# A change to a kernel

A Trainium2 kernel in raw Bass. Each change is traced through the code before it is run; then its result is given, and at the end why.

## The inputs

From the reference program:

~~~python
D_MODEL = 2048
BATCH = 1
SEQ = 256
DEPTH = 1
CHUNK = 64
N_MEM = 256
NORM_EPS = 1e-6
NEG_INF = -1e30
A_HEADS = 8
A_HEAD_DIM = 128
A_WIDTH = A_HEADS * A_HEAD_DIM
A_LEFT_CHUNKS = 8
A_BAND = (A_LEFT_CHUNKS + 1) * CHUNK
REL_CLIP = 128
B_HEADS = 16
B_HEAD_DIM = 64
B_WIDTH = B_HEADS * B_HEAD_DIM
DECAY_LORA = 64
ICLR_LORA = 64
GN_EPS = 64e-5
C_HEADS = 4
C_HEAD_DIM = 256
C_WIDTH = C_HEADS * C_HEAD_DIM
IN_SPLITS = (A_WIDTH,) * 4 + (B_WIDTH,) * 4 + (DECAY_LORA, ICLR_LORA) + (C_WIDTH,) * 2 + (D_MODEL,) * 3
IN_COLS = sum(IN_SPLITS)
BRANCH_WIDTH = D_MODEL // 2
N_BRANCH = 3
ATTN_HEAD_DIM = 128
ATTN_HEADS = BRANCH_WIDTH // ATTN_HEAD_DIM
ATTN_WIDTH = ATTN_HEADS * ATTN_HEAD_DIM
MOBA_BLOCK = 256
MOBA_TOPK = 3
QUERY_CHUNK = 64
GLA_HEADS = 4
GLA_VAL_DIM = BRANCH_WIDTH // GLA_HEADS
GLA_KEY_DIM = GLA_VAL_DIM // 2
GLA_KEY_WIDTH = GLA_HEADS * GLA_KEY_DIM
GLA_VAL_WIDTH = GLA_HEADS * GLA_VAL_DIM
GLA_GATE_RANK = 16
GLA_GATE_TAU = 16.0
GLA_CHUNK = 64
def setup_inputs(seed=0):
    out = dict(first_inputs(seed))
    for name, value in second_inputs(seed + 1).items():
        if name != "x":
            out[name + "_2"] = value
    return out
def setup_inputs(seed=0):
    import zlib
    import numpy as np
    out = dict(_drawn_inputs(seed))
    spreads = {}
    factors = {'a_q_g': 8.0,
     'a_k_g': 7.344,
     'b_mu_w': 29.662,
     'b_k_k': 62.408,
     'b_ln_b': 6.51,
     'mem_norm_g': 8.0,
     'c_q_g': 8.0,
     'c_k_g': 8.0,
     'gla_b_2': 8.0,
     'gla_norm_w_2': 23.996,
     'norm2_w_2': 4.585,
     'final_norm_w_2': 8.481,
     'a_rel_bias': 3.554,
     'b_k_a': 3.817}
    for name, (base, spread) in spreads.items():
        noise = np.random.default_rng([zlib.crc32(name.encode()), seed]).standard_normal(out[name].shape)
        drawn = base * np.exp(spread * noise) if base else spread * noise
        out[name] = jnp.asarray(drawn.astype(out[name].dtype))
    for name, factor in factors.items():
        out[name] = (out[name] * factor).astype(out[name].dtype)
    return out
~~~

## The kernel

This version passes the check below. Parts that the changes do not touch are left out, as marked.

~~~python
from collections import Counter, namedtuple
from contextlib import ExitStack
import numpy as np
import concourse.bass as bass
from concourse import mybir
ALU = mybir.AluOpType
ACT = mybir.ActivationFunctionType
F32 = mybir.dt.float32
F32R = mybir.dt.float32r
U8 = mybir.dt.uint8
AX = mybir.AxisListType.X
P = 128
T = 256
D = 2048
KD = D // P
# ... lines 16 to 21 left out
UNIT = 1024
RING = 4
LEAD = 3
# ... lines 25 to 33 left out
KINDS = {"wide": (2, 4), "rows": (2, 4), "pair": (2, 4), "trio": (2, 3), "narrow": (4, 1)}
DMAS = {"wide": 1, "rows": 1, "pair": 2, "trio": 2, "narrow": 1}
def plan_stream():
    blocks, phases = [], {}
# ... lines 38 to 77 left out
    units, first = [], []
    for m, b in enumerate(blocks):
        first.append(len(units))
        units.extend((m, u) for u in range(b.kt // KINDS[b.kind][0]))
# ... lines 82 to 90 left out
CROSS = {"norm_g": 0, "merged": 4, "norm1_w_2": 8, "merged_2": 12, "norm2_w_2": 16, "ffn": 20}
def build(nc, dram, out):
    blocks, phases, units, first = plan_stream()
    n_units = len(units)
    landed = []
# ... lines 96 to 99 left out
    with ExitStack() as ctx:
        sem_of = {}
        def sem(name):
            if name not in sem_of:
                sem_of[name] = ctx.enter_context(nc.semaphore(name))
            return sem_of[name]
        def sb(name, shape, dt=F32, where=ctx):
            return where.enter_context(nc.sbuf_tensor(name, shape, dt))
        w_raw = sb("w_raw", [P, RING, UNIT])
        w_hi = sb("w_hi", [P, RING, UNIT], F32R)
        w_lo = sb("w_lo", [P, RING, UNIT], F32R)
        xr = sb("xr", [P, 2, D])
        gain = sb("gain", [P, D])
        stat = sb("stat", [P, 16])
        h_hi = sb("h_hi", [P, KD, T], F32R)
        h_lo = sb("h_lo", [P, KD, T], F32R)
# ... lines 116 to 128 left out
        small = sb("small", [P, 32])
# ... lines 130 to 139 left out
        f_t = sb("f_t", [P, 2, UNIT])
        rel = nc.dram_tensor("rel_scratch", (8, 384), F32, kind="Internal")
        def unit_size(n):
            k, tiles = KINDS[blocks[units[n][0]].kind]
            return k * tiles * P
        def area(kb, *shape):
            at, size = int(kb * 256), int(np.prod(shape))
            assert at + size <= ARENA, (kb, shape)
            v = arena[:, at:at + size]
            if len(shape) == 2:
                v = v.rearrange("p (a b) -> p a b", b=shape[1])
            return v
# ... lines 152 to 163 left out
        ps = ctx.enter_context(nc.psum_tensor("ps", [P, 4, 512], F32))
        psA, psB, psC, psD = (ps[:, b, :] for b in range(4))
        psCD = ps[:, 2:4, :].rearrange("p a b -> p (a b)")
# ... lines 167 to 172 stand in the diff
        r_d, r_rkv = area(46.75, 3, T), area(49.75, 3, T)
        r_sg, r_aa, r_kk, r_sq, r_rs = (area(52.75 + j, T) for j in range(5))
        r_cs, r_e1, r_e2 = (area(57.75 + 1.125 * j, 2, CHUNK + 1) for j in range(3))
        r_at, r_bt, r_kt, r_rt, r_rk = (area(61.25 + j, T) for j in range(5))
        r_cm, r_x, r_xt, r_g, r_ak, r_arb, r_ark, r_vbk = (area(66.25 + 2 * j, 4, P) for j in range(8))
        r_s = area(82.25, 64)
        r_w, r_u = r_sg, r_sq
        r_o, r_dd, r_t, r_o2, r_af = r_kk, r_rs, r_d[:, 0, :], r_d[:, 1, :], r_d[:, 2, :]
        mg, sig, prod = area(32, 2, D), area(48, UNIT), area(52, UNIT)
        att_v = area(56, 2, BW)
        att_s, att_pt, att_t = [area(48, 2, T), area(50, 2, T)], area(52, 2, T), area(54, 2 * T)
        a_bias, a_hankel = [area(64, 2, T), area(66, 2, T)], [area(68, T), area(69, T)]
        ext = area(70, 384)[0:8, :]
        hn_sq, hn_rs = area(64, UNIT), area(68, UNIT)
        c_q, c_z = area(72, KB, T), area(16, KB, T)
        sig_c, sig_3 = area(0, 4 * UNIT), area(56, 4 * UNIT)
        mem_rows = [area(56, D), area(64, D)]
        mem_t = [area(24, UNIT), area(28, UNIT)]
        c_k, c_vraw, c_v = area(24, KB, T), area(56, KB, T), area(64, 2, BW)
        c_sq, c_rs = area(48, UNIT), area(52, UNIT)
        c_bias = area(80, 2, T)
        q_all = area(0, 3 * 2 * UNIT)
        q_q, q_k, q_vraw = area(0, KB, T), area(8, KB, T), area(16, KB, T)
        q_bias, q_dist = [area(32, 2, T), area(34, 2, T)], area(36, 2, T)
        l_q, l_k, l_vraw, l_z = area(24, 4, T), area(28, 4, T), area(64, KB, T), area(72, KB, T)
        l_down, l_up, l_v = area(80, T), area(81, 512), area(56, 2, BW)
# ... lines 199 to 215 left out
        class Seen:
            def __init__(self, eng):
                self.eng, self.n = eng, Counter()
            def need(self, name, k=1):
                self.n[name] += k
                self.eng.wait_ge(sem(name), self.n[name])
            def skip(self, name, k=1):
                self.n[name] += k
        def wait_evacuated(eng, m):
            eng.wait_ge(sem(f"evacuated{m % 2}"), m // 2 + 1)
        def units_of(name):
            m0, body = phases[name]
            return range(first[m0], last_unit(m0 + body - 1) + 1)
        def run(unit, name):
            for n in units_of(name):
                unit(n)
        def filler(unit, names):
            todo = [n for name in names for n in units_of(name)]
            def fill(k=1):
                for _ in range(k):
                    if todo:
                        unit(todo.pop(0))
            fill.drain = lambda: fill(len(todo))
            return fill
        def piece(v, j):
            return v[:, :, 512 * j:512 * j + 512]
        def halves(v):
            return v.rearrange("p (a b) -> p a b", a=2)
        def tiles4(v, j):
            return v[:, 4 * j:4 * j + 4, :].rearrange("p a b -> p (a b)")
        def source(b, u):
            per = KINDS[b.kind][0]
            w = dram[b.weight].rearrange("l (k p) n -> (l k) p n", p=P).rearrange("k p n -> p k n")
            w = w[:, per * u:per * u + per, :]
            if b.kind == "narrow":
                return w[:, :, b.col:b.col + 128]
            if b.kind in ("wide", "rows"):
                return w[:, :, b.col:b.col + 512]
            q, base = KINDS[b.kind][1], {"pair": B_COL, "trio": V_COL}[b.kind]
            return w[:, :, base:base + 1024 * q].rearrange("p k (q c) -> p k q c", q=q)[:, :, :, b.col - base:b.col - base + P]
        @block.sync
        def _(sp):
            x_in = dram["x"].rearrange("b (a p) d -> p (b a) d", p=P)
            for j in range(4):
                sp.dma_start(piece(xr, j), piece(x_in, j)).then_inc(sem(f"x_landed{j}"), 16)
            def load_gain(name):
# ... lines 262 to 267 stand in the diff
                sp.dma_start(rows1[v1[name]:v1[name] + rows, :], src).then_inc(sem("rows_landed"), 16)
            n_dma = len(ROWS1)
            for name, rows in ROWS2:
                at = v2[name]
                if name == "b_mu_w":
                    sp.dma_start(rows2[at:at + 1, 0:64], dram["b_mu_w"]).then_inc(sem("rows_landed"), 16)
                    sp.dma_start(rows2[at:at + 1, 64:128], dram["b_mu_a"]).then_inc(sem("rows_landed"), 16)
# ... lines 275 to 277 left out
                if name == "b_r_k":
                    src = src.rearrange("l h d -> l (h d)")
                src = src.rearrange("l k (r c) -> (l k r) c", c=P) if len(src.shape) == 3 else src.rearrange("l (r c) -> (l r) c", c=P)
# ... lines 281 to 300 stand in the diff
                if name == "lora":
                    continue
                if name in ("o", "o2", "ffn_down"):
                    sp.wait_ge(sem("norm_rows"), 4 * ("o", "o2", "ffn_down").index(name) + 4)
                    load_gain({"o": "norm1_w_2", "o2": "norm2_w_2", "ffn_down": "final_norm_w_2"}[name])
# ... lines 306 to 314 stand in the diff
            def link(ins):
                ins.then_inc(sem("pool_step"), 1)
                seen.need("pool_step")
            pool.memset(ident[:], 0.0)
            link(pool.memset(small[:], 0.0))
            link(pool.memset(small[:, 24:25], EPS))
            link(pool.memset(small[:, 25:26], GN_EPS))
            pool.affine_select(out=ident[:], in_=ident[:], compare_op=ALU.not_equal, fill=1.0, base=0,
                               pattern=[[-1, P]], channel_multiplier=1).then_inc(sem("ident_ready"), 1)
# ... lines 324 to 330 left out
            pool.memset(lora[:, 0:1], 0.0)
            pool.memset(r_cs[:, :, 0:1], 0.0).then_inc(sem("zeros_ready"), 1)
            def mask(dst, *selects):
                work = m_work[:, 0:dst.shape[1]]
# ... lines 335 to 413 left out
        def _(act):
            seen = Seen(act)
            def root(dst, src, eps=EPS):
                at = {EPS: 24, GN_EPS: 25, 0.0: 26}[eps]
                act.activation(dst, src, ACT.Sqrt, bias=small[:, at:at + 1]).then_inc(sem("root_ready"), 1)
            def hi(n):
                slot = n % RING
                if n >= RING:
                    act.wait_ge(sem("unit_used"), n - RING + 1)
                act.wait_ge(sem(f"landed{slot}"), landed[n])
                size = unit_size(n)
                act.activation(w_hi[:, slot, 0:size], w_raw[:, slot, 0:size], ACT.Copy).then_inc(sem("hi_done"), 1)
            def evacuate(m):
                b, g = blocks[m], gp[:, m % 2, :]
                done = sem(f"evacuated{m % 2}")
# ... lines 429 to 432 left out
                tiles = g.rearrange("p (a b) -> p a b", b=T)
                if kind == "lora":
                    act.activation(lora[:, 1:T + 1], g[:, 0:T], ACT.Copy).then_inc(done, 1)
                elif kind == "rwkv":
# ... lines 437 to 440 left out
                    act.activation(raw[:, 3, 1:T + 1], tiles[:, 3, :], ACT.Silu).then_inc(done, 1)
                elif kind == "a_cols":
                    dst = (a_q, a_k, a_vraw, a_z)[a // 2][:, 4 * (a % 2):4 * (a % 2) + 4, :]
                    act.activation(dst, tiles, ACT.Silu if a >= 6 else ACT.Copy).then_inc(done, 1)
                elif kind == "c_cols":
                    dst = (c_q, c_z)[a // 2][:, 4 * (a % 2):4 * (a % 2) + 4, :]
                    act.activation(dst, tiles, ACT.Silu if a >= 2 else ACT.Copy).then_inc(done, 1)
                elif kind == "l_cols":
                    dst = (l_q[:, :, :], l_k[:, :, :], l_vraw[:, 0:4, :], l_vraw[:, 4:8, :], l_z[:, 0:4, :], l_z[:, 4:8, :])[a]
                    act.activation(dst, tiles, ACT.Silu if a >= 4 else ACT.Copy).then_inc(done, 1)
                elif kind == "mem":
                    dst = (c_k, c_vraw)[a // 2][:, 4 * (a % 2):4 * (a % 2) + 4, :]
                    act.activation(dst, tiles, ACT.Copy).then_inc(done, 1)
                elif kind == "gla_down":
                    act.activation(l_down, g[:, 0:T], ACT.Copy).then_inc(done, 1)
                elif kind == "conv":
                    if a >= 2:
                        act.wait_ge(sem("conv_done"), a - 1)
                    act.activation(v_raw[a % 2][:, :, :], tiles[:, 0:3, :], ACT.Copy).then_inc(done, 1)
                elif kind == "gate":
                    wait_evacuated(act, m - 1)
                    act.activation(sig, g, ACT.Sigmoid).then_inc(done, 1)
                elif kind in ("gate_c", "gate_3"):
                    dst = sig_c if kind == "gate_c" else sig_3
                    act.activation(dst[:, a * UNIT:(a + 1) * UNIT], g, ACT.Sigmoid).then_inc(done, 1)
# ... lines 466 to 473 stand in the diff
                m, _ = units[n]
                if n == last_unit(m):
                    evacuate(m)
            def cross_high(dst):
                seen.need("cross_turned")
                act.activation(dst, cross[(seen.n["cross_turned"] - 1) % 2], ACT.Copy).then_inc(sem("cross_hi"), 1)
            def row_sums(j, sq, ready):
                ready(j)
                act_n["sums"] += 1
                if act_n["sums"] > 1:
                    act.wait_ge(sem("row_sums"), act_n["sums"] - 1)
                for a in range(2):
                    ins = act.activation(sq[:, a, :], xr[:, a, 512 * j:512 * j + 512], ACT.Square, scale=D ** -0.5,
                                         accum_out=stat[:, 4 * a + j:4 * a + j + 1])
                ins.then_inc(sem("row_sums"), 1)
            def row_root():
                seen.need("row_mean")
                root(stat[:, 8:10], stat[:, 8:10])
            def block_units(m):
                return range(first[m], last_unit(m) + 1)
            def norm_high(fill, k):
                cross_high(tiles4(h_hi, 0))
                cross_high(tiles4(h_hi, 1))
                fill(k)
# ... lines 498 to 510 stand in the diff
            act_n = Counter()
            def heads_norm(src, size, buf, rs, fill, fills, ready=lambda half: None):
                for half in range(2):
                    ready(half)
                    if act_n["hn"]:
                        act.wait_ge(sem("hn_sq_used"), act_n["hn"])
                    act_n["hn"] += 1
                    act.activation(buf, src[:, 4 * half:4 * half + 4, :].rearrange("p a b -> p (a b)"), ACT.Square,
                                   scale=size ** -0.5).then_inc(sem("hn_sq"), 1)
# ... lines 520 to 525 left out
            def attention(which, n_heads, dt, fill, fills):
                h0 = HEAD0[which]
                for h in range(n_heads + 1):
                    if h < n_heads:
# ... lines 530 to 532 left out
                        for tt in range(2):
                            k = 2 * (g % 2) + tt
                            ins = act.activation(s[:, tt, :], s[:, tt, :], ACT.Exp, bias=small[:, k:k + 1],
                                                 accum_out=small[:, 4 + k:5 + k])
# ... lines 537 to 540 left out
            def split_y(g0, dt):
                seen.need("y_t")
                act.activation(y_hi[:, g0 * dt:g0 * dt + dt, :].rearrange("p a b -> p (a b)"), att_t[:, 0:dt * T],
                               ACT.Copy).then_inc(sem("y_hi"), 1)
            def pair(p, fill):
# ... lines 546 to 555 left out
                for c in range(2):
                    act.activation(r_e1[:, c, :], r_cs[:, c, :], ACT.Exp, bias=small[:, 16 + c:17 + c], scale=-KAPPA)
                    ins = act.activation(r_e2[:, c, :], r_cs[:, c, :], ACT.Exp, bias=small[:, 18 + c:19 + c], scale=KAPPA)
                ins.then_inc(sem("decays"), 1)
                fill(3)
                for l in range(1, LEVELS):
                    act.wait_ge(sem("g_done"), p * (LEVELS - 1) + l)
                    act.activation(one_of_pair(r_g, l, 1), packed(psB, l), ACT.Copy).then_inc(sem("g_read"), 1)
# ... lines 564 to 566 left out
                act.activation(r_o, psB[:, 0:T], ACT.Copy).then_inc(sem("o_read"), 1)
                fill()
                act.wait_ge(sem("dev_ready"), p + 1)
                act.activation(r_sq, r_dd, ACT.Square, scale=1.0 / 8).then_inc(sem("dev_sq"), 1)
                act.wait_ge(sem("var_done"), p + 1)
                root(r_aa, psC[:, T:2 * T], GN_EPS)
# ... lines 573 to 584 stand in the diff
            act.wait_ge(sem("lora_shifted"), 1)
            act.activation(lora_x[0:64, :], lora_x[0:64, :], ACT.Tanh).then_inc(sem("lora_ready"), 1)
            fill.drain()
            for p in range(KB):
                fill = filler(unit, [f"B{p + 1}", f"A{p}"] if p + 1 < KB else [f"A{p}", "gate_b0"])
                pair(p, fill)
                fill.drain()
            fill = filler(unit, ["gate_b"])
# ... lines 593 to 595 left out
            fill = filler(unit, ["C"])
            attention("a", 8, 1, fill, 4)
            fill.drain()
            fill = filler(unit, ["gate_a"])
            fill(8)
            for a in range(2):
                act.wait_ge(sem(f"mem_landed{a}"), 16)
                for q in range(2):
                    if a:
                        act.wait_ge(sem("mem_sums"), q + 1)
                    act.activation(mem_t[q], mem_rows[a][:, q * UNIT:(q + 1) * UNIT], ACT.Square, scale=D ** -0.5,
                                   accum_out=small[:, 20 + 2 * a + q:21 + 2 * a + q]).then_inc(sem("mem_sums"), 1)
# ... lines 608 to 611 left out
            act.wait_ge(sem("unit_used"), first[phases["mem"][0]])
            for q in range(4):
                act.wait_ge(sem("turn_copied"), TURNS["a"] + 2 * q + 2)
                act.activation(tiles4((y_hi, y_lo)[q // 2], q % 2), mem_t[q % 2], ACT.Copy).then_inc(sem("mem_hi"), 1)
# ... lines 616 to 637 left out
            act.activation(l_exp, l_exp, ACT.Exp, scale=-1.0).then_inc(sem("act_step"), 1)
# ... lines 639 to 641 left out
            def decays(h):
                cs = l_cs[:, h * T:(h + 1) * T]
                act.activation(l_e1, cs, ACT.Exp, scale=1.0 / 16)
                act.activation(l_e2, cs, ACT.Exp, scale=-1.0 / 16).then_inc(sem("gla_decays"), 1)
            act.wait_ge(sem("gla_cs"), 1)
            decays(0)
            for h in range(4):
                fill(5)
                act.wait_ge(sem("gla_o"), h + 1)
                act.activation(l_sq[:, :, :].rearrange("p a b -> p (a b)"), psC, ACT.Square, scale=1.0 / 16).then_inc(sem("gla_sq"), 1)
# ... lines 652 to 655 left out
                seen.need("gla_y")
                act.activation(y_hi[:, 2 * h:2 * h + 2, :].rearrange("p a b -> p (a b)"), l_y, ACT.Copy).then_inc(sem("y_hi"), 1)
# ... lines 658 to 661 left out
            run(unit, "gate_2")
            act.wait_ge(sem("unit_used"), last_unit(phases["gate_3"][0] - 1) + 1)
            for q in range(2):
                act.wait_ge(sem("conv_done"), 4 * q + 4)
# ... lines 666 to 687 stand in the diff
            def link(ins):
                ins.then_inc(sem("dve_step"), 1)
                seen.need("dve_step")
            def inverse_root(dst, least=None):
                seen.need("root_ready")
                if least is not None:
                    link(dve.tensor_scalar(dst, dst, least, None, ALU.max))
                link(dve.reciprocal(dst, dst))
            def lo(n):
                slot = n % RING
                dve.wait_ge(sem("hi_done"), n + 1)
                size = unit_size(n)
                dve.tensor_tensor(w_lo[:, slot, 0:size], w_raw[:, slot, 0:size], w_hi[:, slot, 0:size].bitcast(F32), ALU.subtract)\
                    .then_inc(sem("lo_done"), 1)
            def evacuate(m):
                b, g = blocks[m], gp[:, m % 2, :]
                done = sem(f"evacuated{m % 2}")
# ... lines 705 to 707 left out
                if kind == "merge0":
                    wait_evacuated(dve, m - 1)
                    dve.tensor_tensor(piece(mg, a), halves(sig), halves(g), ALU.mult).then_inc(done, 1)
                elif kind in ("merge", "merge_c", "merge_3"):
# ... lines 712 to 716 left out
                    dve.tensor_tensor(prod, gate, g, ALU.mult).then_inc(done, 1)
                    wait_evacuated(dve, m)
                    dve.tensor_tensor(piece(mg, a), piece(mg, a), halves(prod), ALU.add).then_inc(sem("added"), 1)
                elif kind == "residual":
# ... lines 721 to 727 stand in the diff
                        dve.wait_ge(sem("gla_zeros"), 1)
                    raw = v_raw[a % 2]
                    link(dve.tensor_tensor(v_cu[:, 2:T + 2], raw[:, 1, :], raw[:, 2, :], ALU.mult))
# ... lines 731 to 734 left out
            def unit(n):
                if n + LEAD < n_units:
                    lo(n + LEAD)
                m, _ = units[n]
                if n == last_unit(m):
                    if blocks[m].evac in ("merge", "merge_c", "merge_3"):
                        dve.wait_ge(sem("lo_done"), n + LEAD + 1)
                    evacuate(m)
            def block_units(m):
                return range(first[m], last_unit(m) + 1)
            def cross_low(dst, rounded):
                seen.need("cross_hi")
                dve.tensor_tensor(dst, cross[(seen.n["cross_hi"] - 1) % 2], rounded.bitcast(F32), ALU.subtract).then_inc(sem("cross_lo"), 1)
            dve_n = Counter()
            def turn(dsts):
                for dst in dsts:
                    seen.need("turned")
                    dve.tensor_copy(dst, ps[:, (seen.n["turned"] - 1) % 2, :]).then_inc(sem("turn_copied"), 1)
# ... lines 753 to 759 stand in the diff
                                                       gain[:, 512 * j:512 * j + 512], ALU.mult, ALU.mult)
                    ins.then_inc(sem("norm_rows"), 1)
                def low(j):
                    cross_low(tiles4(h_lo, j), tiles4(h_hi, j))
                row_scales()
# ... lines 765 to 770 stand in the diff
                fill(1)
                scaled(2)
                fill(k - 1)
                scaled(3)
# ... lines 775 to 787 stand in the diff
                    for hd in range(4 // per_head):
                        r = rs[:, hd * T:(hd + 1) * T]
                        link(dve.reciprocal(r, r))
                        for t in range(hd * per_head, (hd + 1) * per_head):
                            v = dst[:, 4 * half + t, :]
                            ins = dve.scalar_tensor_tensor(v, v, g2(gain, t % per_head), r, ALU.mult, ALU.mult)
# ... lines 794 to 797 left out
            def attention(which, n_heads, dt, biases, z, fill, fills):
                h0 = HEAD0[which]
                scale = (dt * P) ** -0.5
                def scores(h):
# ... lines 802 to 808 left out
                    dve.scalar_tensor_tensor(s[:, :, :].rearrange("p a b -> p (a b)"), ps[:, 2 + g % 2, :], scale,
# ... lines 810 to 813 left out
                    dve.tensor_scalar(small[:, k:k + 2], small[:, 8 + k:10 + k], -1.0, None, ALU.mult).then_inc(sem("max_ready"), 1)
# ... lines 815 to 843 left out
            def pair(p, fill):
# ... lines 845 to 864 left out
                dve.tensor_scalar(small[:, 18:20], mid, -KAPPA, None, ALU.mult).then_inc(sem("mid_ready"), 1)
# ... lines 866 to 925 left out
                link(dve.tensor_scalar(r_dd, r_dd, g2("b_ln_w", p), g2("b_ln_b", p), ALU.mult, ALU.add))
                link(dve.tensor_tensor(r_dd, r_dd, r_kk, ALU.add))
# ... lines 928 to 937 stand in the diff
            link(dve.tensor_copy(vec2[:, 0:n_rows2], psA[:, P:P + n_rows2]))
            dve.tensor_scalar(one_minus_ka[:], vec2[:, v2["b_k_a"]:v2["b_k_a"] + 8], -1.0, 1.0, ALU.mult, ALU.add)\
# ... lines 940 to 943 left out
            link(dve.tensor_tensor(lora_x, lora[:, 0:T], lora[:, 1:T + 1], ALU.subtract))
            dve.scalar_tensor_tensor(lora_x, lora_x, g2("b_mu_w"), lora[:, 1:T + 1], ALU.mult, ALU.add).then_inc(sem("lora_shifted"), 1)
            fill.drain()
            for p in range(KB):
                fill = filler(unit, [f"B{p + 1}", f"A{p}"] if p + 1 < KB else [f"A{p}", "gate_b0"])
# ... lines 949 to 951 left out
            fill = filler(unit, ["gate_b"])
# ... lines 953 to 956 left out
            fill = filler(unit, ["C"])
# ... lines 958 to 960 left out
            fill = filler(unit, ["gate_a"])
# ... lines 962 to 964 left out
            dve.tensor_tensor(small[:, 28:30], sums[:, :, 0], sums[:, :, 1], ALU.add).then_inc(sem("mem_mean"), 1)
            inverse_root(small[:, 28:30])
            for a in range(2):
                dve.tensor_scalar(mem_rows[a], mem_rows[a], small[:, 28 + a:29 + a], None, ALU.mult).then_inc(sem("mem_scaled"), 1)
# ... lines 969 to 975 left out
            for q in range(4):
                if q >= 2:
                    dve.wait_ge(sem("mem_lo"), q - 1)
                for g in range(2):
                    seen.need("turned")
                    src = ps[:, (seen.n["turned"] - 1) % 2, :]
                    for t in range(2):
                        dst = mem_t[q % 2][:, g * 512 + t * T:g * 512 + (t + 1) * T]
# ... lines 984 to 1047 left out
                fill(3)
            fill.drain()
            run(unit, "gate_2")
# ... lines 1051 to 1059 stand in the diff
                for a in range(2):
                    part = xr[:, a, 512 * j:512 * j + 512]
                    ins = dve.tensor_tensor(part, part, gain[:, 512 * j:512 * j + 512], ALU.mult)
# ... lines 1063 to 1070 stand in the diff
                if m == m1 + 1:
                    seen.need("gain_landed", 16)
                if m > m1:
# ... lines 1074 to 1086 stand in the diff
            tiles_of = lambda v, n: [v[:, k, :] for k in range(n)]
            operands = {"h": (tiles_of(h_hi, KD), tiles_of(h_lo, KD)), "y": (tiles_of(y_hi, KB), tiles_of(y_lo, KB)),
                        "f": (tiles_of(f_hi, KF), tiles_of(f_lo, KF)),
                        "mem": (tiles_of(y_hi, KB) + tiles_of(y_lo, KB), tiles_of(mem_lo, KD))}
            def unit(n, part=None):
                m, u = units[n]
                b, slot, s = blocks[m], n % RING, m % 2
                k_tiles, tiles = KINDS[b.kind]
                x_hi, x_lo = operands[b.operand]
                if part != 1:
                    if u == 0 and m >= 2:
                        wait_evacuated(pe, m - 2)
                    pe.wait_ge(sem("lo_done"), n + 1)
                    if m in operand_ready:
                        name, before, size = operand_ready[m]
                        pe.wait_ge(sem(name), before + (u * k_tiles + k_tiles - 1) // size + 1)
                last_k = b.kt - 1
                half = k_tiles // 2
                for j in {None: range(k_tiles), 0: range(half), 1: range(half, k_tiles)}[part]:
                    k = u * k_tiles + j
                    if b.kind == "rows":
                        wh, wl = (w[:, slot, j * 512:(j + 1) * 512] for w in (w_hi, w_lo))
                        for a in range(2):
                            o = gp[:, s, a * 512:(a + 1) * 512]
                            xh, xl = (x[k][:, a * P:(a + 1) * P] for x in (x_hi, x_lo))
                            pe.matmul(o, xh, wh, start=(k == 0), stop=False)
                            pe.matmul(o, xl, wh, start=False, stop=False)
                            ins = pe.matmul(o, xh, wl, start=False, stop=(k == last_k))
                        continue
                    for c in range(tiles):
                        o = gp[:, s, c * T:(c + 1) * T]
                        at = (j * tiles + c) * P
                        wh, wl = w_hi[:, slot, at:at + P], w_lo[:, slot, at:at + P]
                        pe.matmul(o, wh, x_hi[k], start=(k == 0 and c % 2 == 0), stop=False, skip_group_check=True)
                        pe.matmul(o, wh, x_lo[k], start=False, stop=False, skip_group_check=True)
                        ins = pe.matmul(o, wl, x_hi[k], start=False, stop=(k == last_k), skip_group_check=True)
                if part != 0:
                    ins.then_inc(sem("unit_used"), 1)
            def fill_halves(names):
                todo = [(n, part) for name in names for n in units_of(name) for part in range(2)]
                def fill(k=1):
                    for _ in range(int(2 * k)):
                        if todo:
                            n, part = todo.pop(0)
# ... lines 1131 to 1133 left out
            operand_ready = {
# ... lines 1135 to 1139 left out
                phases["o"][0]: ("cross_lo", CROSS["merged"], 4),
                phases["Q"][0]: ("cross_lo", CROSS["norm1_w_2"], 4),
                phases["up_3"][0]: ("y_lo", KB + 24, 4),
                phases["o2"][0]: ("cross_lo", CROSS["merged_2"], 4),
                phases["ffn"][0]: ("cross_lo", CROSS["norm2_w_2"], 4),
                phases["ffn_down"][0]: ("cross_lo", CROSS["ffn"], 4)}
            def block_units(m):
                return range(first[m], last_unit(m) + 1)
            def turn_rows(e, src):
                if e >= 2:
                    pe.wait_ge(sem("cross_lo"), e - 1)
                for c in range(4):
                    for a in range(2):
                        ins = pe.transpose(cross[e % 2][:, c * T + a * P:c * T + (a + 1) * P], src[:, a, c * P:(c + 1) * P], ident[:])
                ins.then_inc(sem("cross_turned"), 1)
            def norm(name, fill, k):
                e = CROSS[name]
                def turn_scaled(j):
                    pe.wait_ge(sem("norm_rows"), 4 * ("norm_g", "norm1_w_2", "norm2_w_2").index(name) + j + 1)
                    turn_rows(e + j, n_x[j % 2])
                turn_scaled(0)
                turn_scaled(1)
                fill(k)
# ... lines 1163 to 1169 stand in the diff
                        unit(n)
                        if n == first[m] + TURN_AT and m0 < m <= m1:
# ... lines 1172 to 1177 stand in the diff
                        pe.wait_ge(sem("turn_copied"), pe_n["turn"] - 1)
                    bank = ps[:, pe_n["turn"] % 2, :]
                    for j, src in enumerate(tiles):
# ... lines 1181 to 1184 left out
            def heads_norm(per_head, buf, fill, fills):
                for _ in range(2):
                    seen.need("hn_sq")
# ... lines 1188 to 1231 left out
            def pair(p, fill):
# ... lines 1233 to 1245 left out
                cols = slice(p * P, (p + 1) * P)
                if p:
                    pe.wait_ge(sem("y_lo"), p)
                pe.matmul(psA[:, 0:T], w2a2[0:64, cols], lora_x[0:64, :], start=True, stop=True).then_inc(sem("rows_done"), 1)
                fill(0.5)
                seen.need("rows_done")
                pe.matmul(psA[:, T:2 * T], w2a2[64:128, cols], lora_x[64:128, :], start=True, stop=True).then_inc(sem("lora_z"), 1)
# ... lines 1253 to 1342 left out
            pe.wait_ge(sem("ident_ready"), 1)
# ... lines 1344 to 1404 left out
            for h in range(4):
# ... lines 1406 to 1416 left out
                for c in range(3):
                    half = slice(64 * (c % 2), 64 * (c % 2) + 64)
# ... lines 1419 to 1439 left out
                fill(5)
            fill.drain()
# ... lines 1442 to 1455 stand in the diff
                        turn_rows(CROSS["ffn"] + i, halves(f_t[:, 1, :]))
def kernel(**inputs):
# ... lines 1458 to 1465 left out
    out = nc.dram_tensor("out_x", (1, T, D), F32, kind="ExternalOutput").ap()
# ... lines 1467 to 1469 left out
~~~

## The check

Each version is built for the chip and then run in the instruction-level simulator with its race detector on. The run must end, and the outputs must be finite and agree with the reference within bounds. A version can fail by a data race, a semaphore race, a deadlock, NaN or inf, wrong values, a read of memory that it has not written, or a refusal by the build. The simulator fills memory that was never written with NaN and refuses most reads of bytes that still belong to an earlier tile. The race detector takes semaphore waits and drains, with what follows from them, as order. Queue order serves between TensorE's matmuls and transposes, except in the row-tile case below; on another engine it does not order a compute instruction's write after an earlier compute instruction's read, whatever the distance. It also counts as data races, when nothing orders them, two engines on one PSUM bank and 32-partition quadrant, reads included; two matmuls from different row tiles of one tiling mode into one bank and quadrant; and two Pool instructions in which different Q7 cores both read or both write the same 16 partitions, the cores being counted from each operand's start partition. A wait on an engine's compute instruction covers its earlier compute instructions. Most reads of SBUF or PSUM bytes last written under another tensor's name are refused, padding included.

## Change 1, to the kernel above

~~~diff
--- before.py
+++ after.py
@@ -167,6 +167,7 @@
         cross = [ps[:, 2 * e:2 * e + 2, :].rearrange("p a b -> p (a b)") for e in range(2)]
         rows1, rows2 = area(16, P), area(16.5, P)
         n_x, n_junk = [area(64, 2, 512), area(68, 2, 512)], area(72, 2, 512)
+        g_x = [area(56 + 4 * j, 2, 512) for j in range(4)]
         a_q, a_k, a_vraw, a_z = area(0, KB, T), area(8, KB, T), area(16, KB, T), area(24, KB, T)
         r_raw = [area(32, 4, T + 1), area(36.25, 4, T + 1)]
         lora, lora_x, w2a2 = area(40.5, T + 1), area(41.75, T), area(42.75, BW)
@@ -262,6 +263,20 @@
                 src = dram[name]
                 sp.dma_start(gain[:], bass.AP(src.tensor, src.offset, [[0, P], [1, D]])).then_inc(sem("gain_landed"), 16)
             load_gain("norm_g")
+            def unit(n):
+                m, u = units[n]
+                b, slot = blocks[m], n % RING
+                if n >= RING:
+                    sp.wait_ge(sem("lo_done"), n - RING + 1)
+                k, tiles = KINDS[b.kind]
+                dst = w_raw[:, slot, 0:k * tiles * P].rearrange("p (k n) -> p k n", k=k)
+                if DMAS[b.kind] == 1:
+                    sp.dma_start(dst, source(b, u)).then_inc(sem(f"landed{slot}"), 16)
+                    return
+                for j in range(k):
+                    sp.dma_start(dst[:, j, :].rearrange("p (q c) -> p q c", q=tiles), source(b, u)[:, j])\
+                        .then_inc(sem(f"landed{slot}"), 16)
+            run(unit, "lora")
             for name, rows in ROWS1:
                 src = dram[name]
                 src = src.rearrange("l (r c) -> (l r) c", c=P) if len(src.shape) == 2 else src.rearrange("(r c) -> r c", c=P)
@@ -281,20 +296,6 @@
                 sp.dma_start(rows2[at:at + rows, :], src).then_inc(sem("rows_landed"), 16)
                 n_dma += 1
             assert n_dma == N_ROW_DMAS
-            def unit(n):
-                m, u = units[n]
-                b, slot = blocks[m], n % RING
-                if n >= RING:
-                    sp.wait_ge(sem("lo_done"), n - RING + 1)
-                k, tiles = KINDS[b.kind]
-                dst = w_raw[:, slot, 0:k * tiles * P].rearrange("p (k n) -> p k n", k=k)
-                if DMAS[b.kind] == 1:
-                    sp.dma_start(dst, source(b, u)).then_inc(sem(f"landed{slot}"), 16)
-                    return
-                for j in range(k):
-                    sp.dma_start(dst[:, j, :].rearrange("p (q c) -> p q c", q=tiles), source(b, u)[:, j])\
-                        .then_inc(sem(f"landed{slot}"), 16)
-            run(unit, "lora")
             sp.dma_start(w2a2[0:64, :], dram["b_w2"].rearrange("l k n -> (l k) n")).then_inc(sem("w2_landed"), 16)
             sp.dma_start(w2a2[64:128, :], dram["b_a2"].rearrange("l k n -> (l k) n")).then_inc(sem("w2_landed"), 16)
             for name in phases:
@@ -306,9 +307,10 @@
                 run(unit, name)
             out_rows = out.rearrange("b (a p) d -> (b a) p d", p=P)
             for a in range(2):
-                sp.wait_ge(sem(f"out_ready{a}"), 1)
-                sp.dma_start(out_rows[a], xr[:, a, :]).then_inc(sem("out_stored"), 16)
-            sp.wait_ge(sem("out_stored"), 32)
+                for part, cols in (("head", slice(0, 1536)), ("tail", slice(1536, D))):
+                    sp.wait_ge(sem(f"out_{part}{a}"), 1)
+                    sp.dma_start(out_rows[a][:, cols], xr[:, a, cols]).then_inc(sem("out_stored"), 16)
+            sp.wait_ge(sem("out_stored"), 64)
         @block.gpsimd
         def _(pool):
             seen = Seen(pool)
@@ -466,8 +468,12 @@
                 elif kind == "q_cols":
                     act.activation(q_all[:, a * UNIT:(a + 1) * UNIT], g, ACT.Copy).then_inc(done, 1)
                 elif kind == "ffn_gate":
+                    act.wait_ge(sem("scale_ready"), 1)
                     wait_evacuated(act, m - 1)
-                    act.activation(f_t[:, 0, :], g, ACT.Silu).then_inc(done, 1)
+                    for t in range(2):
+                        ins = act.activation(f_t[:, 0, t * 512:(t + 1) * 512], g[:, t * 512:(t + 1) * 512], ACT.Silu,
+                                             scale=stat[:, 8 + t:9 + t])
+                    ins.then_inc(done, 1)
             def unit(n):
                 if n + LEAD < n_units:
                     hi(n + LEAD)
@@ -498,13 +504,15 @@
                 cross_high(tiles4(h_hi, 2))
                 fill(k)
                 cross_high(tiles4(h_hi, 3))
-            def up_and_project(up, project, sq):
+            def up_and_project(up, project, sq, next_high=False):
                 m0, m1 = phases[up][0], phases[project][0]
                 for m in range(m0, m1 + 4):
                     for n in block_units(m):
                         unit(n)
                         if n == first[m] + TURN_AT and m0 < m <= m1:
                             cross_high(tiles4(h_hi, m - m0 - 1))
+                        if next_high and m == m1 + 3 and n - first[m] in (2, 4, 6):
+                            cross_high(tiles4(h_hi, (n - first[m]) // 2 - 1))
                     if m >= m1:
                         row_sums(m - m1, sq, lambda j: wait_evacuated(act, m1 + j))
                 row_root()
@@ -573,12 +581,14 @@
                 fill()
                 act.wait_ge(sem("rwkv_t"), p + 1)
                 act.activation(y_hi[:, p, :], r_t, ACT.Copy).then_inc(sem("y_hi"), 1)
-            for n in range(LEAD):
-                hi(n)
+            act.wait_ge(sem("ident_ready"), 1)
+            act.activation(small[:, 27:28], small[:, 26:27], ACT.Sqrt)
             for j in range(4):
                 row_sums(j, n_junk, lambda j: act.wait_ge(sem(f"x_landed{j}"), 16))
-            act.wait_ge(sem("ident_ready"), 1)
+            hi(0)
             row_root()
+            hi(1)
+            hi(2)
             fill = filler(unit, ["lora", "B0"])
             norm_high(fill, 1)
             fill(5)
@@ -666,22 +676,21 @@
                 act.activation(y_hi[:, 4 * q:4 * q + 4, :].rearrange("p a b -> p (a b)"),
                                v_y[:, 4 * q:4 * q + 4, :].rearrange("p a b -> p (a b)"), ACT.Copy).then_inc(sem("y_hi"), 1)
             run(unit, "gate_3")
-            up_and_project("up_3", "o2", n_junk)
-            fill = filler(unit, ["ffn"])
-            norm_high(fill, 2)
+            up_and_project("up_3", "o2", n_junk, True)
             m0, m1 = phases["ffn"][0], phases["ffn_down"][0]
             for m in range(m0, m1 + 4):
                 for n in block_units(m):
-                    if n >= first[m0] + 4:
-                        unit(n)
+                    unit(n)
+                    if n == first[m0] + 1:
+                        cross_high(tiles4(h_hi, 3))
                     if n == first[m] + TURN_AT and m0 < m <= m1 and (m - m0) % 2 == 0:
                         cross_high(tiles4(f_hi, (m - m0) // 2 - 1))
                 if m >= m1:
                     row_sums(m - m1, halves(f_t[:, 0, :]), lambda j: wait_evacuated(act, m1 + j))
             row_root()
-            act.wait_ge(sem("rows_scaled"), 4)
+            act.wait_ge(sem("rows_scaled"), 3)
             act.wait_ge(sem("root_final"), 1)
-            act.activation(xr[:, 1, :], xr[:, 1, :], ACT.Copy, scale=stat[:, 9:10]).then_inc(sem("out_ready1"), 1)
+            act.activation(xr[:, 1, 0:1536], xr[:, 1, 0:1536], ACT.Copy, scale=stat[:, 9:10]).then_inc(sem("out_head1"), 1)
         @block.vector
         def _(dve):
             seen = Seen(dve)
@@ -721,7 +730,11 @@
                     dve.tensor_tensor(piece(xr, a), piece(xr, a), halves(g), ALU.add).then_inc(done, 1)
                 elif kind == "ffn_up":
                     wait_evacuated(dve, m - 1)
-                    dve.tensor_tensor(f_t[:, 1, :], f_t[:, 0, :], g, ALU.mult).then_inc(done, 1)
+                    for t in range(2):
+                        part = slice(t * 512, (t + 1) * 512)
+                        ins = dve.scalar_tensor_tensor(f_t[:, 1, part], g[:, part], stat[:, 8 + t:9 + t], f_t[:, 0, part],
+                                                       ALU.mult, ALU.mult)
+                    ins.then_inc(done, 1)
                 elif kind == "conv":
                     wait_evacuated(dve, m)
                     if a == 0:
@@ -753,7 +766,7 @@
             def row_scales():
                 seen.need("row_sums", 4)
                 dve.tensor_reduce(stat[:, 8:10], stat[:, 0:8].rearrange("p (a b) -> p a b", b=4), AX, ALU.add).then_inc(sem("row_mean"), 1)
-            def norm(fill, k):
+            def norm(fill, k, lead=0):
                 def scaled(j):
                     for a in range(2):
                         ins = dve.scalar_tensor_tensor(n_x[j % 2][:, a, :], xr[:, a, 512 * j:512 * j + 512], stat[:, 8 + a:9 + a],
@@ -765,6 +778,8 @@
                 inverse_root(stat[:, 8:10])
                 seen.need("gain_landed", 16)
                 scaled(0)
+                for n in range(lead):
+                    lo(n)
                 scaled(1)
                 low(0)
                 low(1)
@@ -775,13 +790,23 @@
                 low(2)
                 fill(k)
                 low(3)
-            def up_and_project(up, project):
+            def up_and_project(up, project, next_rows=False):
                 m0, m1 = phases[up][0], phases[project][0]
                 for m in range(m0, m1 + 4):
                     for n in block_units(m):
                         unit(n)
                         if n == first[m] + TURN_AT and m0 < m <= m1:
                             cross_low(tiles4(h_lo, m - m0 - 1), tiles4(h_hi, m - m0 - 1))
+                        if next_rows and m == m1 + 3 and n - first[m] in (2, 4, 6):
+                            j = (n - first[m]) // 2 - 1
+                            cross_low(tiles4(h_lo, j), tiles4(h_hi, j))
+                    if next_rows and m >= m1:
+                        j = m - m1
+                        if j == 0:
+                            seen.need("gain_landed", 16)
+                        wait_evacuated(dve, m)
+                        cols = gain[:, 512 * j:512 * j + 512].unsqueeze(1).to_broadcast([P, 2, 512])
+                        dve.tensor_tensor(g_x[j], piece(xr, j), cols, ALU.mult).then_inc(sem("norm_rows"), 1)
             def heads_norm(dst, gain, per_head, rs, fill, fills):
                 for half in range(2):
                     seen.need("root_ready")
@@ -928,10 +953,8 @@
                 dve.tensor_tensor(r_t, r_dd, raw[:, 3, 1:T + 1], ALU.mult).then_inc(sem("rwkv_t"), 1)
                 fill()
                 low_y(y_hi[:, p, :], y_lo[:, p, :], r_t)
-            for n in range(LEAD):
-                lo(n)
             fill = filler(unit, ["lora", "B0"])
-            norm(fill, 1)
+            norm(fill, 1, LEAD)
             fill(2)
             dve.wait_ge(sem("vec_turned"), 1)
             dve.tensor_copy(vec1[:, 0:n_rows1], psA[:, 0:n_rows1])
@@ -1051,9 +1074,7 @@
             for q in range(2):
                 low_y(y_hi[:, 4 * q:4 * q + 4, :], y_lo[:, 4 * q:4 * q + 4, :], v_y[:, 4 * q:4 * q + 4, :].rearrange("p a b -> p (a b)"))
             run(unit, "gate_3")
-            up_and_project("up_3", "o2")
-            fill = filler(unit, ["ffn"])
-            norm(fill, 2)
+            up_and_project("up_3", "o2", True)
             m0, m1 = phases["ffn"][0], phases["ffn_down"][0]
             def scale_piece(j):
                 seen.need("row_sums")
@@ -1063,8 +1084,14 @@
                 ins.then_inc(sem("rows_scaled"), 1)
             for m in range(m0, m1 + 4):
                 for n in block_units(m):
-                    if n >= first[m0] + 4:
-                        unit(n)
+                    unit(n)
+                    if n == first[m0]:
+                        row_scales()
+                    if n == first[m0] + 1:
+                        seen.need("root_ready")
+                        dve.reciprocal(stat[:, 8:10], stat[:, 8:10]).then_inc(sem("scale_ready"), 1)
+                        cross_low(tiles4(h_lo, 3), tiles4(h_hi, 3))
+                        dve.wait_ge(sem("scale_ready"), 1)
                     if n == first[m] + TURN_AT and m0 < m <= m1 and (m - m0) % 2 == 0:
                         i = (m - m0) // 2 - 1
                         cross_low(tiles4(f_lo, i), tiles4(f_hi, i))
@@ -1074,13 +1101,14 @@
                     scale_piece(m - m1 - 1)
             seen.need("row_sums")
             dve.tensor_reduce(stat[:, 8:10], stat[:, 0:8].rearrange("p (a b) -> p a b", b=4), AX, ALU.add).then_inc(sem("row_mean"), 1)
-            seen.skip("row_sums", -1)
-            scale_piece(3)
             seen.need("root_ready")
             dve.reciprocal(stat[:, 8:10], stat[:, 8:10]).then_inc(sem("root_final"), 1)
             seen.need("root_final")
-            dve.wait_ge(sem("rows_scaled"), 4)
-            dve.tensor_scalar(xr[:, 0, :], xr[:, 0, :], stat[:, 8:9], None, ALU.mult).then_inc(sem("out_ready0"), 1)
+            dve.wait_ge(sem("rows_scaled"), 3)
+            dve.tensor_scalar(xr[:, 0, 0:1536], xr[:, 0, 0:1536], stat[:, 8:9], None, ALU.mult).then_inc(sem("out_head0"), 1)
+            for a in range(2):
+                dve.scalar_tensor_tensor(xr[:, a, 1536:D], xr[:, a, 1536:D], stat[:, 8 + a:9 + a], gain[:, 1536:D],
+                                         ALU.mult, ALU.mult).then_inc(sem(f"out_tail{a}"), 1)
         @block.tensor
         def _(pe):
             seen = Seen(pe)
@@ -1163,7 +1191,7 @@
                 turn_scaled(2)
                 fill(k)
                 turn_scaled(3)
-            def up_and_project(up, project, e, added):
+            def up_and_project(up, project, e, added, next_rows=False):
                 m0, m1 = phases[up][0], phases[project][0]
                 for m in range(m0, m1 + 4):
                     for n in block_units(m):
@@ -1172,6 +1200,11 @@
                             j = m - m0 - 1
                             pe.wait_ge(sem("added"), added + j + 1)
                             turn_rows(e + j, piece(mg, j))
+                        if next_rows and m == m1 + 3 and n - first[m] in (2, 4, 6):
+                            turn_next((n - first[m]) // 2 - 1)
+            def turn_next(j):
+                pe.wait_ge(sem("norm_rows"), 8 + j + 1)
+                turn_rows(CROSS["norm2_w_2"] + j, g_x[j])
             def turn(batches):
                 for tiles in batches:
                     if pe_n["turn"] >= 2:
@@ -1442,14 +1475,13 @@
             pe.wait_ge(sem("y_lo"), KB + 24)
             run(unit, "gate_2")
             run(unit, "gate_3")
-            up_and_project("up_3", "o2", CROSS["merged_2"], 12)
-            fill = filler(unit, ["ffn"])
-            norm("norm2_w_2", fill, 2)
+            up_and_project("up_3", "o2", CROSS["merged_2"], 12, True)
             m0, m1 = phases["ffn"][0], phases["ffn_down"][0]
             for m in range(m0, m1 + 4):
                 for n in block_units(m):
-                    if n >= first[m0] + 4:
-                        unit(n)
+                    unit(n)
+                    if n == first[m0] + 1:
+                        turn_next(3)
                     if n == first[m] + TURN_AT and m0 < m <= m1 and (m - m0) % 2 == 0:
                         i = (m - m0) // 2 - 1
                         wait_evacuated(pe, m - 1)
~~~

### Trace

1. The hunks in order.
- Views: `g_x` adds four [P, 2, 512] areas at 56, 60, 64 and 68 KB.
- SP start: `unit` and `run(unit, "lora")` move ahead of the ROWS1/ROWS2 loads.
- SP end: four stores, waiting on `out_head0/1` and `out_tail0/1`; `out_stored` reaches 64.
- ACT `ffn_gate`: waits on `scale_ready`, then two Silu halves scaled by `stat[:, 8:10]`.
- ACT `up_and_project`: `next_high` adds three `cross_high` calls in block m1+3.
- ACT start: an early Sqrt, and `hi(0..2)` placed around `row_root`.
- ACT FFN: `norm_high` is removed, `cross_high` of tile group 3 comes at `first[m0] + 1`, and `out_head1` covers 1536 columns.
- DVE `ffn_up`: two `scalar_tensor_tensor` halves.
- DVE `norm`: `lead` puts `lo(0..2)` after `scaled(0)`.
- DVE `up_and_project`: three `cross_low` calls and four `g_x` writes that increment `norm_rows`.
- DVE FFN: `norm` is removed; `row_scales`, the reciprocal and `cross_low` of group 3 move into the unit loop.
- DVE tail: the last piece is fused with `gain`.
- PE: `turn_next` three times in m1+3 and once at `first[m0] + 1`.

2. `g_x` memory. Each area is 1024 floats, 4 KB, so the four fill 56 to 72 KB, which is exactly `sig_3 = area(56, 4 * UNIT)`. Can `g_x[0]` be written while a `merge_3` product still reads `sig_3`? The merge does `dve.tensor_tensor(prod, gate, g, ALU.mult).then_inc(done, 1)` and then `wait_evacuated(dve, m)`. The last merge block is m1-1, and `g_x[0]` comes after block m1, so that wait closes it. `n_junk` at 72 KB does not overlap.

3. SP start. `lora` is narrow with 4 k-tiles per unit; 16/4 gives units 0 to 3. All satisfy n < RING, so none waits on `lo_done`, and the row loads still follow.

4. ACT and DVE start. ACT sends four `row_sums`, does `hi(0)`, then `row_root` waits for `row_mean`. DVE `norm` calls `row_scales()` before any `lo`, so `row_mean` arrives without needing `hi_done`. After `scaled(0)`, DVE's `lo(0..2)` needs `hi_done` 1 to 3, which ACT supplies after `row_root`. Startup is acyclic. `small[:, 26:27]` is zeroed by the pool memset before `ident_ready`, and ACT waits on that.

5. `h_hi` reuse in the last o2 block. It is of rows kind with 2 k-tiles and 8 units. At offsets 2, 4 and 6, PE has issued k up to 5, 9 and 13, then transposes; `cross_high` overwrites tiles 0-3, 4-7 and 8-11. TensorE matmuls complete in program order (the Trainium skill, "TensorE: Matmul & The Clock Gate"), so `cross_turned` covers the matmul reads. `h_lo` follows through `cross_hi`. Group 3 comes after all of o2.

6. PSUM of the cross. For e = 16, `turn_rows` waits `cross_lo` >= 15, so e = 14, the last user of these banks, has been read. e = 17 and 18 wait for 16 and 17. The ffn operand waits are 17 for u = 0 and 1, 18 for u = 2 and 3, and 20 for u = 6 and 7. Group 3 is turned after u = 1, so these waits do not block its producer.

7. Gain. `norm_rows` is 8 after norm1, so the o2 gain load proceeds; the `g_x` writes make 9 to 12. The `ffn_down` load waits for 12, the last of them. `turn_next(j)` waits for 9 + j, matching the four writers.

8. The order around the row root at the o2/ffn boundary. Let F = `first[m0]` for ffn. ACT's `unit(n)` does `hi(n + LEAD)` with LEAD = 3. Its last unit inside `up_and_project` is F - 1, giving `hi(F + 2)`, so `hi_done` = F + 3. Next comes `row_sums` for piece 3, then `row_root()`, still inside `up_and_project`. It does `seen.need("row_mean")`, whose third value is required here: norm_g and norm1 used the first two.

9. Who sends the third `row_mean`? On DVE the direct `norm(fill, 2)`, which began with `row_scales()`, is gone. The new loop is `unit(n)` first and then `if n == first[m0]: row_scales()`. `unit(F)` does `lo(F + 3)`, which executes `dve.wait_ge(sem("hi_done"), n + 1)` with n = F + 3, so it requires `hi_done` >= F + 4. Only ACT's `hi(F + 3)` supplies that, called from ACT's `unit(F)`, which stands after `up_and_project` and hence after `row_root()`.

10. Can the cycle be avoided? ACT waits in `row_root` for `row_mean` 3; DVE waits in `lo(F + 3)` for `hi_done` F + 4; each increment stands behind the other's wait in its own stream. An off-by-one check: startup does `hi(0)`, `hi(1)`, `hi(2)`, giving 3; each of units 0 to F - 1 adds one, giving F + 3. The need is F + 4, one short. The guard `n + LEAD < n_units` is true, since the ffn and ffn_down units follow. The third `row_mean` cannot come from `up_and_project` on DVE: its new branch only multiplies into `g_x` and calls `cross_low`. The later `tensor_reduce` into `row_mean` is past the whole FFN loop.

11. The other engines cannot break it. PE runs unit F, F + 1 and F + 2 on `lo_done` up to F + 3, subject to its other waits, and needs F + 4 for unit F + 3. SP's loads wait on `lo_done` as well. Neither increments `hi_done` or `row_mean`. The stop is in the instruction order, independent of timing.

12. FFN scaling. Multiplying `g` by `stat[:, 8 + t]` per token half matches the rows layout turned through `halves(f_t)`. ACT waits `scale_ready`; DVE waits on it too. Each `scalar_tensor_tensor` has one PSUM tensor input, `g`, and its `f_t` input in SBUF, which is legal.

13. Tail. `scale_piece(0..2)` plus the later `need` consume four `row_sums`, so dropping the `skip` is consistent. `rows_scaled` 3 covers columns 0 to 1535. The tail piece is scaled by `stat` and `gain` in one instruction, and 4 stores times 16 give 64.

14. Weighing: memory reuse, cross counts, gain and tail close. Steps 8 to 10 give a two-engine cycle, certain on every schedule, at the first ffn unit and before any output. The forecast is a deadlock between ACT in `row_root` and DVE in `lo(F + 3)`.

Verdict before the run: it deadlocks (chance of passing: 3 in 100).

### Result

The version deadlocked.

~~~text
DeadlockException: Deadlock detected!
simulate(): machine quiescent with 11 timeline(s) still parked — deadlock:
  Core 0: ACT waits for DVE, DVE waits for ACT.
  Core 0: ACT is stuck at I-5463 (Activation, kernel.py:420): row_mean (Sem145) is 2 and must be >= 3. DVE I-9485 (TensorReduce, kernel.py:768) would add 1, but comes 1 instruction after I-9483, where DVE is stuck; 1 more instruction would add to it.
  Core 0: DVE is stuck at I-9483 (TensorTensor, kernel.py:709): hi_done (Sem144) is 715 and must be >= 716. ACT I-5466 (Activation, kernel.py:427) would add 1, but comes 2 instructions after I-5463, where ACT is stuck; 260 more instructions would add to it.
  Core 0: PL is stuck at I-28994 (EventSemaphore, just after kernel.py:414): barrier_Pool_Activation_PE_DVE_SP_gather (Sem96) is 0 and must be >= 4. ACT I-28985 (Drain, just after kernel.py:693) would add 1, but comes 586 instructions after I-5463, where ACT is stuck; 3 more instructions would add to it.
  Core 0: PE is stuck at I-25426 (Even
~~~

## Trying a fix

Steps 8 to 10 found it: ACT in `row_root()` sees `row_mean` at 2, needing 3; DVE in `lo(F + 3)` sees `hi_done` at 715 = F + 3, needing 716, so F is 712. The PE line is cut. DVE must run `row_scales()` before `unit(F)`; ACT's order can stay.

~~~diff
--- before.py
+++ after.py
@@ -1085,7 +1085,7 @@
             for m in range(m0, m1 + 4):
                 for n in block_units(m):
-                    unit(n)
                     if n == first[m0]:
                         row_scales()
+                    unit(n)
                     if n == first[m0] + 1:
                         seen.need("root_ready")
~~~

`row_scales()` now needs only the twelfth `row_sums`, which ACT sends before `row_root()` once DVE has evacuated block m1+3. Then `row_mean` 3 frees ACT for `hi(F + 3)`. The turn of group 3 at F + 1 needs `lo_done` F + 2, `norm_rows` 12 and `cross_lo` 18, all available. Counts are unchanged. The main risk is a race or wrong value in the FFN scaling or the fused tail, which the deadlock hid; it looks small. Chance of passing: 85 in 100.

The patched version passed the check.

The pass confirms that calling `row_scales()` ahead of `unit(F)` breaks the cycle, and that no race or wrong value in the FFN scaling or the tail lay behind it for the check; the patched version was not run on a chip. It is a cure. It gives up `lo(F + 3)` ahead of the reduction on DVE. "DVE must run" is too strong: `row_root()` behind ACT's `unit(F)` would also break the cycle.

## Why change 1 failed

The rule that decides it comes from the code, and the message confirms it: each engine executes its stream's waits in order, so two waits whose increments stand behind each other never end. Before the change, `norm(fill, 2)` protected these lines, because it reached its reduction before any further `lo`.

A chip would hang too (not run): the Trainium skill's "Debugging Trainium Hangs" names an unsatisfiable set of semaphore waits as a cause of hangs.

The trace in hindsight. The forecast was right, and steps 8 to 10 decided it. Step 3 takes lora as narrow, and steps 5 and 6 take o2 as rows and ffn as two k-tiles per unit; those block kinds stand in left-out lines. The cycle does not depend on them. The patched version keeps the `g_x` areas, cross counts, gain loads and tail that steps 2, 5, 6, 7 and 13 closed, and its pass supports those closures in the simulator. Step 4 is inexact on one increment: ACT supplies `hi_done` 1 by `hi(0)` before `row_root()`, and only 2 and 3 after it; startup is acyclic all the same. The trace named no second fault, and the run showed none.

To carry over. When a reduction moves behind a unit call that prefetches `LEAD` units ahead, compare the order on both engines: either the reduction comes before the prefetch's wait, or the partner issues the prefetch increment before it waits for the reduction's semaphore.
